# A change to a kernel

A Trainium2 kernel in raw Bass. Each change is traced through the code before it is run; then its result is given, and at the end why.

## The inputs

From the reference program:

~~~python
D_MODEL = 1024
BATCH = 1
SEQ = 512
DEPTH = 2
D_MIX = D_MODEL
HG_HEADS = 4
HG_DK = 128
HG_DV = 128
HG_W = HG_HEADS * HG_DV
HG_CHUNK = 64
NSA_HEADS = 8
NSA_KV_HEADS = 2
NSA_DH = 64
NSA_G = NSA_HEADS // NSA_KV_HEADS
NSA_W = NSA_HEADS * NSA_DH
KV_W = NSA_KV_HEADS * NSA_DH
CMP_BLOCK = 32
CMP_STRIDE = 16
CMP_HIDDEN = 128
SLC_BLOCK = 64
SLC_TOPK = 16
SLC_Q_BLOCK = 64
WINDOW = 512
Q_BLOCK = 128
FORCE_SCORE = 1e4
ROPE_THETA = 500000.0
ROPE_DIM = NSA_DH // 4
PLE_DIM = 256
RMS_EPS = 1e-6
IN_SPLITS = (HG_W,) * 5 + (NSA_W,) + (KV_W,) * 6 + (3 * NSA_HEADS, NSA_W)
IN_COLS = 5 * HG_W + NSA_W + 6 * KV_W + 3 * NSA_HEADS + NSA_W
N_MIXERS = 3
MEM_LEN = 256
DA_HEADS = 8
DA_HEAD_DIM = 64
DA_QBLOCK = 128
ROPE_THETA_2 = 10000.0
POOL_WINDOWS = (2, 4, 8, 16)
POOL_GROUPS = len(POOL_WINDOWS)
POOL_GROUP_DIM = D_MODEL // POOL_GROUPS
RET_HEADS = 4
RET_QK_DIM = D_MODEL // RET_HEADS
RET_V_DIM = 2 * RET_QK_DIM
RET_CHUNK = 128
XA_HEADS = 4
D_FF = 2816
LN_EPS = 1e-5
def setup_inputs(seed=0):
    out = dict(first_inputs(seed))
    for name, value in second_inputs(seed + 1).items():
        if name != "x":
            out[name + "_2"] = value
    return out
def setup_inputs(seed=0):
    import zlib
    import numpy as np
    out = dict(_drawn_inputs(seed))
    spreads = {}
    factors = {'norm_g': 2.875,
     'hgrn_onorm_g': 6.525,
     'nsa_qnorm_g': 8.0,
     'nsa_knorm_g': 8.0,
     'cmp_pe': 6.379,
     'ple_norm_g': 7.566,
     'da_lam_k_2': 2.735,
     'da_subln_g_2': 23.909,
     'pool_b_2': 4.067,
     'pool_scale_2': 25.389}
    for name, (base, spread) in spreads.items():
        noise = np.random.default_rng([zlib.crc32(name.encode()), seed]).standard_normal(out[name].shape)
        drawn = base * np.exp(spread * noise) if base else spread * noise
        out[name] = __import__('jax').numpy.asarray(drawn.astype(out[name].dtype))
    for name, factor in factors.items():
        out[name] = (out[name] * factor).astype(out[name].dtype)
    return out
~~~

## The kernel

This version passes the check below. Parts that the changes do not touch are left out, as marked.

~~~python
from contextlib import ExitStack
import numpy as np
import concourse.bass as bass
from concourse import mybir
P = 128
T = 512
TT = T // P
D = 1024
KC = D // P
DEPTH = 2
NF = 22
MEM = 256
# ... lines 13 to 28 left out
RING = 4
TAIL = 3
RMS_EPS = 1e-6
LN_EPS = 1e-5
ALPHA = (2 * DEPTH) ** 0.25
# ... lines 34 to 50 left out
CC, NCONST = columns([("mean", P), ("ident", P), ("block", P), ("e64", 32), ("e128", 32), ("rot", P)])
COUNTS = {
    "sumsq": dict(sq=KC, s2=KC - 2),
    "rms": dict(stat=1, act_stat=1, var=1, v=KC, xh=KC, xl=KC),
    "ln": dict(stat=2, act_stat=2, var=1, v=KC, xh=KC, xl=KC, hn=KC),
    "split": dict(xh=KC, xl=KC),
    "front": dict(slab=36, prod=36, took=2, ev_a=ACT_TOOK[-1], ev_v=DVE_TOOK[-1], kk=8, blocks=32, cmp_p=5, cmp_a=5,
                  cmp_v=3, lvl_k=4 * (LEVELS - 2), lvl_v=4 * LEVELS, lvl_p=4 * LEVELS, lbs=2, ax=12, hpv=4, ob=4,
# ... lines 59 to 68 stand in the diff
    "da_norm": dict(gst=8, gsq=8, gvar=1, gact=1, grs=1, gbc=8, gused=8),
    "xa_project": dict(slab=24, prod=16, took=10),
    "xa": dict(qk=16, ex=16, mx=16, pn=16, tr=16, pt=16, pv=4, oe=8),
    "xa_rest": dict(slab=8, prod=4, took=4),
    "pool": dict(slab=16, prod=12, took=6, pl=KC, plp=4, plz=KC, ple=KC, r=KC, sq=KC, s2=KC - 2),
    "split_memory": dict(msplit=2),
}
def plan():
    order = [("sumsq", 0, 0)]
    for l in range(DEPTH):
        order += [("rms", l, 0), ("front", l, 0), ("nsa", l, 0), ("split", l, 0), ("w_out", l, 0),
# ... lines 80 to 92 left out
    for kind, layer, which in order:
        add = dict(COUNTS[kind])
# ... lines 95 to 104 left out
        before = stages[-1]["kind"] if stages else None
        stages.append(dict(kind=kind, layer=layer, which=which, before=before, pooled=before == "pool",
                           own_sq=before in ("sumsq", "pg", "pool"), **now))
# ... lines 108 to 110 left out
class Steps:
    def __init__(self, eng, sem):
        self.eng, self.sem, self.n, self.reg = eng, sem, 0, None
    def __call__(self, ins):
        ins.then_inc(self.sem, 1)
# ... lines 116 to 128 left out
def program(nc, x_t, slabs, prm1, prm2, consts, rope, masks, cmp_tab, spread, causal, w1, pp_w, p_t,
            pool_w, mem_t, positions, out):
    f32, f32r, bf16, i32 = mybir.dt.float32, mybir.dt.float32r, mybir.dt.bfloat16, mybir.dt.int32
    A, F, AX = mybir.AluOpType, mybir.ActivationFunctionType, mybir.AxisListType.X
    stages, total = plan()
    n_slabs = total["slab"]
    assert n_slabs == slabs.shape[0] and n_slabs % 4 == 0, (n_slabs, slabs.shape)
    ctx = ExitStack()
    with ctx:
# ... lines 138 to 156 left out
        sq = keep("sq", [P, 2, T])
        s12 = keep("s12", [P, 2, T])
        s1, s2 = s12[:, 0, :], s12[:, 1, :]
# ... lines 160 to 174 left out
        xh, xl = keep("xh", [P, KC, T], f32r), keep("xl", [P, KC, T], f32r)
# ... lines 176 to 225 left out
        bank = [ctx.enter_context(nc.psum_tensor(f"bank{i}", [P, T], f32)) for i in range(8)]
        mean_m = cst[:, CC["mean"]:CC["mean"] + P]
# ... lines 228 to 240 left out
            return 0 if j % 2 == 0 else 6
        def stat_banks(st):
            if st["pooled"]:
                return bank[2][:], bank[3][:], bank[6][:]
            if st["kind"] == "ln":
# ... lines 246 to 253 stand in the diff
            m = 2 ** (lv - 2)
            nb = T // (2 * m)
            tot = proj[:, HF + hd, :] if m == 1 else (tot_a if lv % 2 else tot_b)[:, hd, 0:2 * nb]
            q = proj[:, HQ + hd, :].rearrange("p (b two m) -> p b two m", two=2, m=m)[:, :, 1, :]
            k = hk[:, hd, :].rearrange("p (b two m) -> p b two m", two=2, m=m)[:, :, 0, :]
# ... lines 259 to 264 left out
        w_high, w_low = sem("w_high"), sem("w_low")
        prod = sem("prod")
        took_a, took_v = sem("took_a"), sem("took_v")
# ... lines 268 to 272 left out
        S = {k: sem("s_" + k) for k in total if k not in ("slab", "prod", "took")}
# ... lines 274 to 276 left out
        def _(sp):
# ... lines 278 to 284 left out
            with sp.Fori(1, n_slabs // RING) as i:
                for n in range(RING):
                    sp.wait_ge(w_low, i * RING + (n - RING + 1))
# ... lines 288 to 295 left out
        def _(pool):
            def low(n, i=None):
                pool.wait_ge(w_high, n + 1 if i is None else i * RING + (n + 1))
                nc.gpsimd.tensor_tensor(wl[:, n % RING, :], raw[:, n % RING, :], wh[:, n % RING, :], A.subtract
                                        ).then_inc(w_low, 1)
            def lows(first, count):
                with pool.Fori(0, count // RING) as i:
                    for n in range(RING):
                        low(first + n, i)
                for n in range(count // RING * RING, count):
                    low(first + n)
            def norm(st):
                for c in range(KC):
                    pool.wait_ge(S["xh"], st["xh"] + c + 1)
                    if st["kind"] == "ln":
# ... lines 311 to 316 stand in the diff
                for c in range(1, KC):
                    nc.gpsimd.tensor_tensor(h[:, c, :], h[:, c, :], s1, A.subtract).then_inc(centred, 1)
            def cosines(st, n, ready, x, table):
                for j in range(n):
# ... lines 321 to 324 left out
                    nc.gpsimd.tensor_tensor(sq[:, j % 2, :], x(j), table[:, 0, :], A.mult).then_inc(S["xcos"], 1)
# ... lines 326 to 372 left out
            lows(0, RING)
            for st, after in zip(stages, stages[1:] + [total]):
                if st["kind"] in ("rms", "ln") and after["xh"] > st["xh"]:
                    norm(st)
                elif st is stages[-1]:
                    centre_last(st)
                elif st["kind"] == "front":
                    front(st)
                elif st["kind"] == "nsa":
                    nsa(st)
# ... lines 383 to 388 stand in the diff
        def _(pe):
            def passes(dst, high_l, low_l, high_r, low_r, first, last):
                w = dst.shape[1]
                cut = w // 2 if w == T else w
                parts = [slice(a, a + cut) for a in range(0, w, cut)]
                for n, c in enumerate(parts):
                    nc.tensor.matmul(dst[:, c], high_l, high_r[:, c], start=first and n == 0, stop=False)
                for c in parts:
                    nc.tensor.matmul(dst[:, c], high_l, low_r[:, c], start=False, stop=False)
                for n, c in enumerate(parts):
                    out = nc.tensor.matmul(dst[:, c], low_l, high_r[:, c], start=False,
                                           stop=last and n == len(parts) - 1)
                return out
            def tile_of(n, j):
                return wh[:, n % RING, j * P:(j + 1) * P], wl[:, n % RING, j * P:(j + 1) * P]
# ... lines 404 to 412 left out
            def pair(slab, kind, act_h, act_l, w, high_in=None, low_in=None):
                banks = [bank[2 * kind + o][:, 0:w] for o in range(2)]
                for k in range(KC if low_in is None else KC + 1):
                    if low_in is None:
                        if high_in is not None:
                            high_in(k)
                        for o in range(2):
                            a, b = tile_of(slab + o, k)
                            last = passes(banks[o], a, b, act_h[:, k, :], act_l[:, k, :], k == 0, k == KC - 1)
                        continue
                    if k < KC:
                        high_in(k)
                        for o in range(2):
                            a, b = tile_of(slab + o, k)
                            part(banks[o], ((a, act_h[:, k, :]), (b, act_h[:, k, :])), k == 0, False)
                    if k:
                        low_in(k - 1)
                        for o in range(2):
                            a, _ = tile_of(slab + o, k - 1)
                            last = part(banks[o], ((a, act_l[:, k - 1, :]),), False, k == KC)
                return last
            def products(st, slab, ticket, step, pairs, split_base, act_h=xh, act_l=xl, w=T, resumed=False):
                if not resumed:
                    pe.wait_ge(took_a, ticket)
                    pe.wait_ge(took_v, ticket)
                def high_in(k):
                    pe.wait_ge(S["xh"], split_base + k + 1)
                def low_in(k):
                    pe.wait_ge(S["xl"], split_base + k + 1)
                def two(i):
                    for j in range(2):
                        pe.wait_ge(w_low, i * 4 + (slab + 2 * j + 2))
                        if ticket + j > 0:
                            pe.wait_ge(took_a, i * 2 + (ticket + j - 1))
                            pe.wait_ge(took_v, i * 2 + (ticket + j - 1))
                        two_steps = (high_in, low_in) if split_base is not None and j == 0 else ()
                        pair(slab + 2 * j, j, act_h, act_l, w, *two_steps).then_inc(prod, 1)
                if pairs == 2:
                    two(0)
                else:
                    with pe.Fori(0, pairs // 2) as i:
                        two(i)
            def token_major(slab, ticket, banks, act_h, act_l, tiles, w, split_base):
                pe.wait_ge(took_a, ticket)
                pe.wait_ge(took_v, ticket)
                for s in range(4):
                    pe.wait_ge(w_low, slab + s + 1)
# ... lines 460 to 463 left out
                    for c, low in steps:
                        if split_base is not None:
                            pe.wait_ge(S["xl" if low else "xh"], split_base + c + 1)
                        k = c % 2
                        b_h, b_l = wh[:, n, k * 512:k * 512 + w], wl[:, n, k * 512:k * 512 + w]
                        for t in range(tiles):
                            ts = slice(t * P, (t + 1) * P)
                            terms = ((act_l[:, c, ts], b_h),) if low else ((act_h[:, c, ts], b_h), (act_h[:, c, ts], b_l))
                            last = part(bank[banks + t][:, 0:w], terms, c == 0 and not low, c == KC - 1 and low)
                    last.then_inc(prod, 1)
            def rms(st):
                if st["pooled"]:
                    return
                b_mean, b_sq, _ = stat_banks(st)
                if st["kind"] == "ln":
                    pe.wait_ge(S["s1"], st["s1"])
                    nc.tensor.matmul(b_mean, mean_m, s1, start=True, stop=False)
# ... lines 481 to 492 stand in the diff
                    pe.wait_ge(side_in, 16 * (3 + 3 * st["layer"]))
# ... lines 494 to 500 stand in the diff
                    pe.wait_ge(S["sq"], st["sq"] - (1 if st["own_sq"] and o == 0 else 0))
                    if o and st["took"]:
                        pe.wait_ge(took_a, st["took"])
                    last = nc.tensor.matmul(b_sq, mean_m, sq[:, o, :], start=False, stop=(o == 1))
                last.then_inc(S["stat"], 1)
            def front(st):
                token_major(st["slab"], st["took"], 4, xh, xl, TT, T, st["xl"] - KC)
                token_major(st["slab"] + 4, st["took"], 0, xh, xl, TT, VG, None)
                chunk0 = st["slab"] + 8
                def chunk(j, ks):
                    if ks[0] == 0:
                        pe.wait_ge(w_low, chunk0 + j + 1)
                        if j == 0:
                            pe.wait_ge(took_a, st["took"] + 1)
                            pe.wait_ge(took_v, st["took"] + 1)
# ... lines 516 to 588 left out
                pe.wait_ge(took_a, st["took"] + 2)
                pe.wait_ge(took_v, st["took"] + 2)
# ... lines 591 to 677 left out
            def nsa(st):
# ... lines 679 to 722 left out
                for u in range(UNITS):
# ... lines 724 to 735 left out
                        turn(u, i)
                    if u:
                        values_unit(u - 1)
                    if more:
                        score_step(u + 1, 2)
# ... lines 741 to 747 stand in the diff
                                            pin[:, k, :], start=(k == 0), stop=(k == 1))
                return last
            def pg(st):
                pe.wait_ge(took_a, st["took"])
                pe.wait_ge(took_v, st["took"])
                for o in range(2):
                    embed(1, o)
                for j in range(4):
                    pe.wait_ge(w_low, st["slab"] + 2 * j + 2)
                    if j >= 2:
                        pe.wait_ge(took_v, st["took"] + j - 1)
                        pe.wait_ge(took_a, st["took"] + j - 1)
                    two_steps = (lambda k: pe.wait_ge(S["xh"], st["xh"] - KC + k + 1),
                                 lambda k: pe.wait_ge(S["xl"], st["xl"] - KC + k + 1)) if j == 0 else ()
# ... lines 762 to 771 left out
            def ffn_out(st):
                def one(slab, k_h, k_l, first):
                    for o in (4, 5, 6, 7, 0, 1, 2, 3):
                        if first and o < 4 and o % 2 == 0:
                            pe.wait_ge(took_a, st["took"] - 1 + o // 2)
                            pe.wait_ge(took_v, st["took"] - 1 + o // 2)
                        a, b = tile_of(slab, o)
                        last = passes(bank[o][:], a, b, k_h, k_l, first, False)
                    last.then_inc(prod, 1)
                for k in range(TAIL):
                    pe.wait_ge(w_low, st["slab"] + k + 1)
                    pe.wait_ge(S["hl"], st["hl"] - NF + k + 1)
                    one(st["slab"] + k, hh[:, k, :], hl[:, k, :], k == 0)
                with pe.Fori(0, (NF - 2 * TAIL) // 4) as i:
                    for n in range(TAIL, TAIL + 4):
                        pe.wait_ge(w_low, i * 4 + (st["slab"] + n + 1))
                        pe.wait_ge(S["hl"], i * 4 + (st["hl"] - NF + n + 1))
                        one(st["slab"] + n, flat(hh[:, bass.ds(i * 4 + n, 1), :]), flat(hl[:, bass.ds(i * 4 + n, 1), :]),
                            False)
                pe.wait_ge(w_low, st["slab"] + NF)
                pe.wait_ge(S["hl"], st["hl"])
                for o in range(KC):
# ... lines 794 to 800 stand in the diff
                pe.wait_ge(took_v, st["took"])
                for j in range(KC):
                    pe.wait_ge(w_low, st["slab"] + 2 * j + 2)
                    if j >= 2:
                        pe.wait_ge(S["rin"], st["rin"] + 2 * (j - 2) + 2)
                        pe.wait_ge(S["rcp"], st["rcp"] + 2 * (j - 2) + 2)
                    steps = (lambda k: pe.wait_ge(S["xh"], st["xh"] - KC + k + 1),
                             lambda k: pe.wait_ge(S["xl"], st["xl"] - KC + k + 1)) if j == 0 else ()
                    pair(st["slab"] + 2 * j, j % 2, xh, xl, T, *steps).then_inc(prod, 1)
                token_major(st["slab"] + 16, st["took"], 4, xh, xl, TT, T, None)
                pe.wait_ge(S["rin"], st["rin"] + 16)
                pe.wait_ge(S["rcp"], st["rcp"] + 16)
                token_major(st["slab"] + 20, st["took"], 0, xh, xl, TT, T, None)
            def da(st):
                pe.wait_ge(took_a, st["took"])
                pe.wait_ge(took_v, st["took"])
                pe.wait_ge(S["dp_v"], st["dp_v"])
                nc.tensor.matmul(bank[6][:, 0:2], mean_m, lam[:, 0:2], start=True, stop=True).then_inc(S["dp_p"], 1)
# ... lines 819 to 873 left out
            def xa(st):
                tiles_left = 0 if st["layer"] else 2
                pe.wait_ge(took_a, st["took"] - tiles_left)
                pe.wait_ge(took_v, st["took"] - tiles_left)
# ... lines 878 to 906 left out
            def pool_mix(st):
                pe.wait_ge(S["msplit"], st["msplit"])
                pe.wait_ge(took_a, st["took"])
                pe.wait_ge(took_v, st["took"])
                def keys_pair(j):
                    pe.wait_ge(w_low, st["slab"] + 2 * j + 2)
                    if j >= 2:
                        pe.wait_ge(took_a, st["took"] + j - 1)
                        pe.wait_ge(took_v, st["took"] + j - 1)
                    pair(st["slab"] + 2 * j, j % 2, mh, ml, MEM).then_inc(prod, 1)
# ... lines 917 to 930 left out
                pe.wait_ge(took_a, st["took"] + 3)
                pe.wait_ge(took_v, st["took"] + 3)
# ... lines 933 to 935 left out
                pe.wait_ge(took_a, st["took"] + 4)
                pe.wait_ge(took_v, st["took"] + 4)
                def statistics(c):
                    pe.wait_ge(S["r"], st["r"] + c + 1)
                    first = nc.tensor.matmul(bank[2][:], mean_m, h[:, c, :], start=(c == 0), stop=(c == KC - 1))
                    pe.wait_ge(S["sq"], st["sq"] + c + 1)
                    second = nc.tensor.matmul(bank[3][:], mean_m, sq[:, c % 2, :], start=(c == 0), stop=(c == KC - 1))
                    if c == KC - 1:
                        first.then_inc(S["stat"], 1)
                        second.then_inc(S["stat"], 1)
                    elif c < KC - 2:
                        second.then_inc(S["s2"], 1)
# ... lines 948 to 968 left out
        def _(act):
            step = Steps(act, act_steps)
            table = nc.scalar.preload_act_table
            def high(n, slab=None):
                if isinstance(n, int):
                    if n >= n_slabs:
                        return
                    act.wait_ge(raw_in[n % RING], 16 * (n // RING + 1))
                    slot = n % RING
                else:
                    i, at = n
                    act.wait_ge(raw_in[at % RING], i * 16 + 16 * (at // RING + 1))
                    slot = at % RING
                nc.scalar.copy(wh[:, slot, :], raw[:, slot, :]).then_inc(w_high, 1)
            def squares(st, c):
                act.wait_ge(S["r"], st["r"] + c + 1)
                if c >= 2:
                    act.wait_ge(S["s2"], st["s2"] + c - 1)
                nc.scalar.activation(sq[:, c % 2, :], h[:, c, :], F.Square).then_inc(S["sq"], 1)
            def sumsq(st):
                for c in range(KC):
                    act.wait_ge(x_in[c], 16)
                    if c >= 2:
                        act.wait_ge(S["s2"], st["s2"] + c - 1)
                    nc.scalar.activation(sq[:, c % 2, :], h[:, c, :], F.Square).then_inc(S["sq"], 1)
            def pair_squares(st, j):
                for c in (2 * j, 2 * j + 1):
                    if c % 2:
# ... lines 997 to 1006 stand in the diff
                high(st["slab"] + 2 * j + RING + 1)
                for o in range(2):
                    nc.scalar.copy(xk[:, 2 * j + o, :], bank[2 * (j % 2) + o][:, 0:MEM]).then_inc(took_v if o else took_a, 1)
            def norm(st):
                last_one = st["kind"] == "ln" and (st["layer"], st["which"]) == (1, 3)
                b_mean, b_var, b_y = stat_banks(st)
                act.wait_ge(S["stat"], st["stat"] + 1)
                if (st["kind"], st["layer"], st["which"]) == ("ln", 0, 0):
                    act.dma_start(dpos[:], positions.broadcast_to([P, T])).then_inc(block2_in, 16)
                    act.dma_start(dspr[:], spread).then_inc(block2_in, 16)
# ... lines 1017 to 1025 stand in the diff
                    act.wait_ge(S["v"], st["v"] + c + 1)
                    v = tb[:, c % 2, :]
                    if st["kind"] == "rms":
                        nc.scalar.copy(xh[:, c, :], v).then_inc(S["xh"], 1)
                    else:
                        b = par(COL2, "ln_b", (st["layer"] * 4 + st["which"]) * KC + c)
                        if last_one:
                            nc.scalar.activation(h[:, c, :], v, F.Identity, bias=b).then_inc(final, 1)
                        elif (st["layer"], st["which"]) == (1, 0):
                            nc.scalar.activation(h[:, c, :], v, F.Identity, bias=b).then_inc(S["hn"], 1)
                        else:
                            nc.scalar.activation(xh[:, c, :], v, F.Identity, bias=b).then_inc(S["xh"], 1)
                            nc.scalar.activation(h[:, c, :], v, F.Identity, bias=b).then_inc(S["hn"], 1)
            def split(st):
                if st["which"] == 0:
                    act.wait_ge(S["pv"], st["pv"] - 1)
                    for c in range(KC):
# ... lines 1043 to 1046 left out
                        nc.scalar.copy(xh[:, c, :], proj[:, (HGO if c < 4 else NZ - 4) + c, :]).then_inc(S["xh"], 1)
                elif st["which"] == 1:
                    for c in range(KC):
                        act.wait_ge(S["r"], st["r"] - KC + c + 1)
                        nc.scalar.copy(xh[:, c, :], h[:, c, :]).then_inc(S["xh"], 1)
# ... lines 1052 to 1054 left out
                else:
                    for c in range(KC):
                        act.wait_ge(S["oe"], st["oe"] - KC + c + 1)
                        nc.scalar.copy(xh[:, c, :], xq[:, c, :]).then_inc(S["xh"], 1)
            def copy_pairs(st, slab, ticket, step0, pairs, dst, w=T):
                def two(i):
                    for j in range(2):
                        act.wait_ge(prod, i * 2 + (step0 + j + 1))
                        high((i, slab + 2 * j + RING))
                        high((i, slab + 2 * j + RING + 1))
                        nc.scalar.copy(flat(dst[:, bass.ds(i * 4 + 2 * j, 1), :]), bank[2 * j][:, 0:w]
                                       ).then_inc(took_a, 1)
                with act.Fori(0, pairs // 2) as i:
                    two(i)
            def copy_tiles(slab, step0, banks, tiles, dst, w):
                for s in range(4):
                    act.wait_ge(prod, step0 + s + 1)
# ... lines 1072 to 1076 left out
                last.then_inc(took_a, 1)
            def front(st):
                act.wait_ge(S["xl"], st["xl"])
                act.wait_ge(S["v"], st["v"])
                act.dma_start(w1v[:], w1[st["layer"], 1]).then_inc(side_in, 16)
                copy_tiles(st["slab"], st["prod"], 4, TT, vt[:], T)
                copy_tiles(st["slab"] + 4, st["prod"] + 4, 0, TT, vgt[:], VG)
# ... lines 1084 to 1110 left out
                def square(at, j, ap):
                    if j >= 2:
                        act.wait_ge(S["gst"], st["gst"] + at + j - 1)
                    nc.scalar.activation(sq[:, j % 2, :], ap, F.Square).then_inc(S["gsq"], 1)
# ... lines 1115 to 1204 left out
                nc.scalar.activation(tb[0:16, 0, :], s2[0:16, :], F.Abs_reciprocal_sqrt).then_inc(S["gact"], 1)
# ... lines 1206 to 1212 left out
            def group_rstd(st):
                table(F.Abs_reciprocal_sqrt)
                act.wait_ge(S["gvar"], st["gvar"] + 1)
                nc.scalar.activation(sg[0:16, 0, :], s2[0:16, :], F.Abs_reciprocal_sqrt).then_inc(S["gact"], 1)
            def group_squares(st, chunks):
                for j, ap in enumerate(chunks):
                    if j >= 2:
                        act.wait_ge(S["gst"], st["gst"] + j - 1)
                    nc.scalar.activation(sq[:, j % 2, :], ap, F.Square).then_inc(S["gsq"], 1)
# ... lines 1222 to 1268 left out
            def w_out(st):
                table(F.Abs_reciprocal_sqrt)
                for j in range(4):
                    act.wait_ge(prod, st["prod"] + j + 1)
                    high(st["slab"] + 2 * j + RING)
# ... lines 1274 to 1280 stand in the diff
                    if j < 3:
                        act.wait_ge(prod, st["prod"] + j + 1)
                        high(st["slab"] + 2 * j + RING)
                        high(st["slab"] + 2 * j + RING + 1)
                    else:
                        act.wait_ge(S["gates"], st["gates"] + 1)
                    if j:
                        act.wait_ge(took_v, st["took"] + j)
                    step(nc.scalar.activation(sg[:, 0, :], bank[gates_home(j)][:], F.Sigmoid))
                    nc.scalar.activation(sg[:, 1, :], bank[gates_home(j) + 1][:], F.Sigmoid).then_inc(took_a, 1)
                    if st["layer"] == 0:
                        if j == 3:
                            table(F.Abs_reciprocal_sqrt)
                            high(st["slab"] + 2 * j + RING)
# ... lines 1295 to 1301 left out
            def ffn_in(st):
                table(F.Silu)
                def two(i):
                    for j in range(2):
                        act.wait_ge(prod, i * 2 + (st["prod"] + j + 1))
                        nc.scalar.activation(sg[:, j, :], bank[2 * j][:], F.Silu).then_inc(took_a, 1)
                        high((i, st["slab"] + 2 * j + RING))
                        high((i, st["slab"] + 2 * j + RING + 1))
                        act.wait_ge(took_v, i * 2 + (st["took"] + j + 1))
                        nc.scalar.copy(flat(hh[:, bass.ds(i * 2 + j, 1), :]), tb[:, j, :]).then_inc(S["hh"], 1)
                with act.Fori(0, NF // 2) as i:
                    two(i)
            def ffn_out(st):
                table(F.Abs_reciprocal_sqrt)
                with act.Fori(0, (NF - 2 * TAIL) // 4) as i:
                    for n in range(4):
                        act.wait_ge(prod, i * 4 + (st["prod"] + n + 1))
                        high((i, st["slab"] + n + RING))
                for k in range(NF - 2 * TAIL, NF - TAIL):
                    act.wait_ge(prod, st["prod"] + k + 1)
# ... lines 1322 to 1331 stand in the diff
                nc.scalar.activation(drop[:, 1, :], tb[:, 0, :], F.Sin).then_inc(S["dp_a"], 1)
                act.wait_ge(S["dp_v"], st["dp_v"] + 3)
                nc.scalar.activation(drop[:, 0, :], tb[:, 1, :], F.Sin).then_inc(S["dp_a"], 1)
            def da_project(st):
# ... lines 1336 to 1352 left out
                    copy_tiles(st["slab"] + 16 + 4 * half, st["prod"] + 8 + 4 * half, 4 - 4 * half, TT,
                               dv[:, :, 512 * half:512 * half + 512], T)
# ... lines 1355 to 1394 left out
            def da_norm(st):
# ... lines 1396 to 1398 left out
                for c in range(KC):
                    act.wait_ge(S["gused"], st["gused"] + c + 1)
                    nc.scalar.copy(xh[:, c, :], dq[:, c, :]).then_inc(S["xh"], 1)
# ... lines 1402 to 1405 left out
                    copy_tiles(st["slab"] + 16 + 4 * half, st["prod"] + 8 + 4 * half, 4 + 2 * half, MT,
                               xv[:, :, 512 * half:512 * half + 512], T)
            def xa(st):
                table(F.Exp)
                def one(u, t):
                    exp(st, u, t, 1.0 / 16, xpa[:, u % 2, t, :], MEM)
# ... lines 1412 to 1422 left out
            def pool_mix(st):
# ... lines 1424 to 1454 left out
                def values_half(half):
                    for t in range(MT):
                        nc.scalar.copy(xv[:, t, half * T:half * T + T], bank[4 + t][:]).then_inc(took_v if t else took_a, 1)
# ... lines 1458 to 1483 left out
            does = dict(rms=norm, ln=norm, split=split, front=front, nsa=nsa, w_out=w_out, pg=pg, ffn_in=ffn_in,
                        ffn_out=ffn_out, da_prep=da_prep, da_project=da_project, da=da, da_norm=da_norm,
                        xa_project=xa_project, xa=xa, pool=pool_mix, xa_rest=xa_rest, split_memory=split_memory)
            for st in stages[1:]:
                if st["kind"] in does:
                    if st["kind"] == "ln" and (st["layer"], st["which"]) == (1, 0):
                        act.dma_start(pside[:], pool_w).then_inc(side_in, 16)
                    does[st["kind"]](st)
        @blk.vector
        def _(dve):
            step = Steps(dve, dve_steps)
            V = nc.vector
            def newton(y, var, tmp, dst):
# ... lines 1497 to 1513 stand in the diff
                dve.wait_ge(S["xh"], st["xh"] + c + 1)
                V.tensor_tensor(xl[:, c, :], src, xh[:, c, :], A.subtract).then_inc(S["xl"], 1)
                dve.wait_ge(S["xl"], st["xl"] + c + 1)
            def norm(st):
                ln = st["kind"] == "ln"
                last_one = ln and (st["layer"], st["which"]) == (1, 3)
                unsplit = ln and (st["layer"], st["which"]) == (1, 0)
                var, (b_mean, b_var, b_y) = sq[:, 0, :], stat_banks(st)
                if ln:
                    if (st["layer"], st["which"]) == (0, 0):
                        dve.wait_ge(side_in, 16 * 7)
                    eps = LN_EPS * (4 if st["which"] in (0, 3) else 1)
                    dve.wait_ge(S["act_stat"], st["act_stat"] + 1)
                    if last_one:
                        V.tensor_copy(s1, b_mean).then_inc(mean_kept, 1)
                    dve.wait_ge(S["stat"], st["stat"] + 2)
                    step(V.tensor_tensor(b_var, b_var, sg[:, 0, :], A.subtract))
                    V.tensor_scalar(var, b_var, 0.0, eps, A.max, A.add).then_inc(S["var"], 1)
                    step(V.tensor_tensor(sg[:, 0, :], h[:, 0, :], b_mean, A.subtract))
                    dve.wait_ge(S["act_stat"], st["act_stat"] + 2)
                else:
                    dve.wait_ge(S["stat"], st["stat"] + 1)
                    V.tensor_scalar(var, b_var, RMS_EPS, None, A.add).then_inc(S["var"], 1)
# ... lines 1537 to 1541 left out
                for c in range(KC):
# ... lines 1543 to 1551 left out
                    else:
                        g = par(COL1, "norm_g" if st["which"] == 0 else "ple_g", st["layer"] * KC + c)
                        src = h[:, c, :]
                        if c >= 2:
                            dve.wait_ge(S["xl"], st["xl"] + c - 1)
# ... lines 1557 to 1561 left out
                elif not last_one:
                    dve.wait_ge(S["xl"], st["xl"] + KC)
# ... lines 1564 to 1566 left out
            def copy_pairs(step0, pairs, dst, w=T):
                with dve.Fori(0, pairs // 2) as i:
                    for j in range(2):
                        dve.wait_ge(prod, i * 2 + (step0 + j + 1))
                        V.tensor_copy(flat(dst[:, bass.ds(i * 4 + 2 * j + 1, 1), :]), bank[2 * j + 1][:, 0:w]
                                      ).then_inc(took_v, 1)
            def copy_tiles(step0, banks, tiles, dst, w):
                dve.wait_ge(prod, step0 + 4)
# ... lines 1575 to 1578 left out
                last.then_inc(took_v, 1)
            def group_rstd(st, n, eps):
                dve.wait_ge(S["gst"], st["gst"] + n)
                V.tensor_scalar(s2[0:16, :], bank[0][0:16, :], eps, None, A.add).then_inc(S["gvar"], 1)
                dve.wait_ge(S["gvar"], st["gvar"] + 1)
                dve.wait_ge(S["gact"], st["gact"] + 1)
                newton(sg[0:16, 0, :], s2[0:16, :], sg[0:16, 1, :], s1[0:16, :]).then_inc(S["grs"], 1)
            def front(st):
                copy_tiles(st["prod"], 4, TT, vt[:], T)
                copy_tiles(st["prod"] + 4, 0, TT, vgt[:], VG)
# ... lines 1589 to 1591 left out
                def rows_var(nth, n):
                    dve.wait_ge(S["gst"], st["gst"] + n)
                    V.tensor_scalar(s2[0:16, :], bank[6][0:16, :], RMS_EPS, None, A.add).then_inc(S["gvar"], 1)
                def rows_rstd(nth, w):
                    dve.wait_ge(S["gvar"], st["gvar"] + nth + 1)
                    dve.wait_ge(S["gact"], st["gact"] + nth + 1)
                    newton(w[0:16, 0, :], s2[0:16, :], w[0:16, 1, :], s1[0:16, :]).then_inc(S["grs"], 1)
# ... lines 1599 to 1664 left out
                def turn(j):
# ... lines 1666 to 1669 left out
                    if j < 4:
                        V.tensor_tensor(proj[:, HQ + j, :], x, m, A.add).then_inc(S["roped"], 1)
# ... lines 1672 to 1719 left out
            def nsa(st):
# ... lines 1721 to 1757 left out
                for u in range(UNITS):
                    peaks(u + 1, 0)
                    weigh(u, 2)
                    peaks(u + 1, 1)
                    weigh(u + 1, 0)
                    peaks(u + 1, 2)
                    weigh(u + 1, 1)
# ... lines 1765 to 1810 stand in the diff
                        if st["layer"]:
                            for c in range(KC - 2):
                                lower(st, c, h[:, c, :])
                        dve.wait_ge(prod, st["prod"] + 4)
                    step(V.tensor_tensor(tb[:, 0, :], sg[:, 0, :], bank[embed_home(j)][:], A.mult))
                    V.tensor_tensor(tb[:, 1, :], sg[:, 1, :], bank[embed_home(j) + 1][:], A.mult).then_inc(took_v, 1)
                    dve.wait_ge(took_v, st["took"] + j + 1)
                    for o in range(2):
                        c = 2 * j + o
                        V.tensor_tensor(h[:, c, :], h[:, c, :], tb[:, o, :], A.add).then_inc(S["r"], 1)
                    if st["layer"]:
                        dve.wait_ge(S["r"], st["r"] + 2 * j + 2)
                        continue
                    for o in range(2):
                        add_squares(st, 2 * j + o, S["sq"], st["sq"] + 2 * j + o + 1)
            def ffn_in(st):
                with dve.Fori(0, NF // 2) as i:
                    for j in range(2):
                        dve.wait_ge(took_a, i * 2 + (st["took"] + j + 1))
                        V.tensor_tensor(tb[:, j, :], sg[:, j, :], bank[2 * j + 1][:], A.mult).then_inc(took_v, 1)
# ... lines 1831 to 1856 left out
            def da_project(st):
# ... lines 1858 to 1863 left out
                def roped(j, o):
# ... lines 1865 to 1867 left out
                    V.tensor_tensor(home(c), home(c), turning(j, o), A.add).then_inc(S["roped"], 1)
# ... lines 1869 to 1877 left out
                    copy_tiles(st["prod"] + 8 + 4 * half, 4 - 4 * half, TT, dv[:, :, 512 * half:512 * half + 512], T)
            def da(st):
# ... lines 1880 to 1889 left out
                def mix(u, i):
# ... lines 1891 to 1901 left out
                    for t in STEPS[i]:
                        e, p0, p1 = entry(t, 1), da_cols(u, 0, t), da_cols(u, 1, t)
                        V.scalar_tensor_tensor(out=p1, in0=p1, scalar=small[:, 3, u % 2, e:e + 1], in1=p0, op0=A.mult,
                                               op1=A.add).then_inc(S["pn"], 1)
# ... lines 1906 to 1934 left out
                    copy_tiles(st["prod"] + 8 + 4 * half, 4 + 2 * half, MT, xv[:, :, 512 * half:512 * half + 512], T)
# ... lines 1936 to 1994 left out
            does = dict(sumsq=sumsq, rms=norm, ln=norm, split=split, front=front, nsa=nsa, w_out=w_out, pg=pg, ffn_in=ffn_in,
                        ffn_out=ffn_out, da_prep=da_prep, da_project=da_project, da=da,
# ... lines 1997 to 2038 left out
    return dict(consts=consts, rope=rope, masks=masks, cmp_tab=cmp_tab, spread=spread.reshape(16, 8 * P),
                causal=causal, inv=inv2[np.arange(P) % 32][:, None],
                cnt=np.tile(cnt.reshape(1, 64), (P, 1)))
# ... lines 2042 to 2145 left out
~~~

## The check

Each version is built for the chip and then run in the instruction-level simulator with its race detector on. The run must end, and the outputs must be finite and agree with the reference within bounds. A version can fail by a data race, a semaphore race, a deadlock, NaN or inf, wrong values, a read of memory that it has not written, or a refusal by the build. The simulator fills memory that was never written with NaN and refuses most reads of bytes that still belong to an earlier tile.

## Change 1, to the kernel above

~~~diff
--- before.py
+++ after.py
@@ -59,10 +59,10 @@
                   gst=10, gsq=10, gvar=2, gact=2, grs=2, gbc=10, gused=10, rot=6, roped=6, xcos=6,
                   sil=1, ca_p=1, ca_v=2, ca_a=4, ca_t=1),
     "nsa": dict(qk=24, ex=64, mx=24, pn=24, tr=48, pt=48, pv=8, oe=4, yg=4, yh=4),
-    "w_out": dict(slab=8, prod=4, took=4, r=KC // 2, sq=KC // 2, s2=KC - 2, s1=1, e2=1),
+    "w_out": dict(slab=8, prod=5, took=4, r=KC // 2, sq=KC // 2, s2=KC - 1, s1=KC - 2),
     "pg": dict(slab=8, prod=4, took=4, gates=1, r=KC, sq=KC, s2=KC - 2),
     "ffn_in": dict(slab=2 * NF, prod=NF, took=NF, hh=NF, hv=NF, hl=NF),
-    "ffn_out": dict(slab=NF, prod=NF - TAIL + 4, took=4, r=KC // 2, sq=KC // 2, s2=KC - 2, s1=1, e2=1),
+    "ffn_out": dict(slab=NF, prod=NF - TAIL + 5, took=4, r=KC // 2, sq=KC // 2, s2=KC - 1, s1=KC - 2),
     "da_project": dict(slab=24, prod=16, took=2, rin=16, rcp=16, roped=16),
     "da_prep": dict(dp_v=3, dp_a=3, dp_p=1),
     "da": dict(qk=24, ex=64, mx=24, pn=32, tr=32, pt=32, pv=8, oe=8),
@@ -246,8 +246,8 @@
                 return bank[4][:], bank[5][:], bank[6][:]
             v = 0 if st["which"] == 0 else 4
             return None, bank[v][:], bank[v + 1][:]
-        def last_even_square(kind):
-            return bank[0 if kind == "ffn_out" else 7][:]
+        def square_home(kind, c):
+            return sq[:, 1, :] if c == KC - 1 else bank[(0 if kind == "ffn_out" else 6) + c % 2][:]
         def cat(ap, n):
             return ap.rearrange("p (m o) -> p m o", o=1).broadcast_to([P, ap.shape[1], n])
         def level(lv, hd):
@@ -311,6 +311,35 @@
                         pool.wait_ge(S["hn"], st["hn"] + c + 1)
                     nc.gpsimd.tensor_tensor(xl[:, c, :], h[:, c, :] if st["kind"] == "ln" else tb[:, c % 2, :],
                                             xh[:, c, :], A.subtract).then_inc(S["xl"], 1)
+            def sums(st, j):
+                for c in (2 * j, 2 * j + 1):
+                    if c == KC - 1:
+                        return
+                    if c % 2:
+                        pool.wait_ge(took_v, st["took"] + j + 1)
+                    else:
+                        pool.wait_ge(S["r"], st["r"] + j + 1)
+                    if c == 0:
+                        continue
+                    if c > 1:
+                        pool.wait_ge(S["s1"], st["s1"] + c - 1)
+                    nc.gpsimd.tensor_tensor(s1, h[:, 0, :] if c == 1 else s1, h[:, c, :], A.add).then_inc(S["s1"], 1)
+            def w_out(st):
+                for j in range(4):
+                    if j < 3:
+                        low(st["slab"] + 2 * j + RING)
+                        low(st["slab"] + 2 * j + RING + 1)
+                    else:
+                        low(st["slab"] + 2 * j + RING)
+                    if st["which"]:
+                        sums(st, j)
+                low(st["slab"] + 7 + RING)
+            def ffn_out(st, n):
+                lows(st["slab"] + RING, min(NF - TAIL, n))
+                for j in range(4):
+                    sums(st, j)
+                for k in range(NF - TAIL, n):
+                    low(st["slab"] + k + RING)
             def centre_last(st):
                 pool.wait_ge(mean_kept, 1)
                 pool.wait_ge(S["stat"], st["stat"] + 2)
@@ -383,6 +412,10 @@
                 elif st["kind"] == "split_memory":
                     pool.wait_ge(S["msplit"], st["msplit"] + 1)
                     nc.gpsimd.tensor_tensor(ml[:], xm[:], mh[:], A.subtract).then_inc(S["msplit"], 1)
+                elif st["kind"] == "w_out":
+                    w_out(st)
+                elif st["kind"] == "ffn_out":
+                    ffn_out(st, min(NF, n_slabs - st["slab"] - RING))
                 elif after["slab"] > st["slab"]:
                     lows(st["slab"] + RING, min(after["slab"] + RING, n_slabs) - st["slab"] - RING)
         @blk.tensor
@@ -481,12 +514,8 @@
                 pe.wait_ge(S["s2"], st["s2"])
                 nc.tensor.matmul(b_sq, mean_m, s2, start=True, stop=False)
                 if st["kind"] == "ln":
-                    for c in (KC - 2, KC - 1):
-                        pe.wait_ge(S["r"], st["r"])
-                        if c == KC - 1:
-                            pe.wait_ge(took_v, st["took"])
-                        last = nc.tensor.matmul(b_mean, mean_m, h[:, c, :], start=False, stop=(c == KC - 1))
-                    last.then_inc(S["stat"], 1)
+                    pe.wait_ge(took_v, st["took"])
+                    nc.tensor.matmul(b_mean, mean_m, h[:, KC - 1, :], start=False, stop=True).then_inc(S["stat"], 1)
                 if st["kind"] == "rms" and st["which"] == 1:
                     pe.wait_ge(took_a, st["took"] - 1)
                     pe.wait_ge(took_v, st["took"] - 1)
@@ -494,7 +523,7 @@
                     embed(0, 0)
                     embed(0, 1)
                 if not st["own_sq"]:
-                    pe.wait_ge(S["e2"], st["e2"])
+                    pe.wait_ge(took_a, st["took"])
                     nc.tensor.matmul(b_sq, mean_m, sq[:, 1, :], start=False, stop=True).then_inc(S["stat"], 1)
                     return
                 for o in range(2):
@@ -741,7 +770,19 @@
                     turn(u, 5)
                 values_unit(UNITS - 1)
             def w_out(st):
-                products(st, st["slab"], st["took"], st["prod"], 4, st["xl"] - KC)
+                products(st, st["slab"], st["took"], st["prod"], 2, st["xl"] - KC)
+                for j in (2, 3):
+                    pe.wait_ge(w_low, st["slab"] + 2 * j + 2)
+                    pe.wait_ge(took_a, st["took"] + j - 1)
+                    pe.wait_ge(took_v, st["took"] + j - 1)
+                    if j == 2:
+                        pair(st["slab"] + 4, 0, xh, xl, T).then_inc(prod, 1)
+                        continue
+                    for o in range(2):
+                        for k in range(KC):
+                            a, b = tile_of(st["slab"] + 6 + o, k)
+                            last = passes(bank[2 + o][:], a, b, xh[:, k, :], xl[:, k, :], k == 0, k == KC - 1)
+                        last.then_inc(prod, 1)
             def embed(j, o):
                 for k in range(2):
                     last = nc.tensor.matmul(bank[embed_home(j) + o][:], side[:, 2 * (2 * j + o) + k, :],
@@ -794,7 +835,7 @@
                     for k in range(NF - TAIL, NF):
                         a, b = tile_of(st["slab"] + k, o)
                         last = passes(bank[o][:], a, b, hh[:, k, :], hl[:, k, :], False, k == NF - 1)
-                    if o % 2:
+                    if o % 2 or o == KC - 2:
                         last.then_inc(prod, 1)
             def da_project(st):
                 pe.wait_ge(took_a, st["took"])
@@ -997,10 +1038,13 @@
                         act.wait_ge(took_v, st["took"] + j + 1)
                     else:
                         act.wait_ge(S["r"], st["r"] + j + 1)
-                    if c >= 2:
+                    if 2 <= c < KC - 1:
                         act.wait_ge(S["s2"], st["s2"] + c - 1)
-                    nc.scalar.activation(last_even_square(st["kind"]) if c == KC - 2 else sq[:, c % 2, :], h[:, c, :],
+                    nc.scalar.activation(square_home(st["kind"], c), h[:, c, :],
                                          F.Square).then_inc(took_a if c % 2 else S["sq"], 1)
+                    if c == KC - 2 and st["kind"] == "ffn_out":
+                        act.wait_ge(prod, st["prod"] + NF - TAIL + 5)
+                        high(st["slab"] + NF - TAIL + RING)
             def memory_pair(st, j):
                 act.wait_ge(prod, st["prod"] + j + 1)
                 high(st["slab"] + 2 * j + RING)
@@ -1017,9 +1061,14 @@
                 if st["kind"] == "ln":
                     nc.scalar.activation(sg[:, 0, :], b_mean, F.Square).then_inc(S["act_stat"], 1)
                 if st["before"] == "ffn_out":
+                    high(st["slab"] - 2 + RING)
+                elif st["before"] == "w_out" and st["kind"] == "ln":
+                    act.wait_ge(prod, st["prod"])
                     high(st["slab"] - 1 + RING)
                 act.wait_ge(S["var"], st["var"] + 1)
                 nc.scalar.activation(b_y, sq[:, 0, :], F.Abs_reciprocal_sqrt).then_inc(S["act_stat"], 1)
+                if st["before"] == "ffn_out":
+                    high(st["slab"] - 1 + RING)
                 for c in range(KC):
                     if (st["kind"], st["layer"], st["which"]) == ("ln", 1, 0) and c in (2, 6):
                         memory_pair(st, 0 if c == 2 else 1)
@@ -1274,7 +1323,9 @@
                     if j < 3:
                         high(st["slab"] + 2 * j + RING + 1)
                     pair_squares(st, j)
-                high(st["slab"] + 7 + RING)
+                if st["which"] == 0:
+                    act.wait_ge(prod, st["prod"] + 5)
+                    high(st["slab"] + 7 + RING)
             def pg(st):
                 table(F.Sigmoid)
                 for j in range(4):
@@ -1322,10 +1373,7 @@
                     high(st["slab"] + k + RING)
                 for j in range(4):
                     act.wait_ge(prod, st["prod"] + NF - TAIL + j + 1)
-                    if j == 3:
-                        high(st["slab"] + NF - TAIL + RING)
                     pair_squares(st, j)
-                high(st["slab"] + NF - TAIL + RING + 1)
             def da_prep(st):
                 table(F.Sin)
                 act.wait_ge(S["dp_v"], st["dp_v"] + 2)
@@ -1497,17 +1545,13 @@
                 step(V.scalar_tensor_tensor(out=tmp, in0=y, scalar=-0.5, in1=y, op0=A.mult, op1=A.mult))
                 step(V.tensor_tensor(tmp, tmp, var, A.mult))
                 return V.scalar_tensor_tensor(out=dst, in0=tmp, scalar=1.5, in1=y, op0=A.add, op1=A.mult)
-            def clear_sums(ln):
-                step(V.memset(s2, 0.0))
-                if ln:
-                    step(V.memset(s1, 0.0))
             def add_squares(st, c, sem_, value):
                 dve.wait_ge(sem_, value)
                 if c < KC - 2:
                     V.tensor_tensor(s2, s2, sq[:, c % 2, :], A.add).then_inc(S["s2"], 1)
                     dve.wait_ge(S["s2"], st["s2"] + c + 1)
             def sumsq(st):
-                clear_sums(False)
+                step(V.memset(s2, 0.0))
                 for c in range(KC):
                     add_squares(st, c, S["sq"], st["sq"] + c + 1)
             def lower(st, c, src):
@@ -1765,46 +1809,38 @@
                     if u >= 2 and u % 2 == 0:
                         out_pair(u // 2 - 1)
                 out_pair(3)
-            def residual(st, j, a, banks, ln):
-                for o in range(2):
-                    c = 2 * j + o
-                    ins = V.scalar_tensor_tensor(out=h[:, c, :], in0=h[:, c, :], scalar=a, in1=bank[banks + o][:],
-                                                 op0=A.mult, op1=A.add)
-                    if o:
-                        ins.then_inc(took_v, 1)
-                        dve.wait_ge(took_v, st["took"] + j + 1)
+            def residual(st, j, a, banks, step0):
+                def one(c, b):
+                    return V.scalar_tensor_tensor(out=h[:, c, :], in0=h[:, c, :], scalar=a, in1=b, op0=A.mult, op1=A.add)
+                def squares(c):
+                    if c % 2:
+                        dve.wait_ge(took_a, st["took"] + j + 1)
                     else:
-                        ins.then_inc(S["r"], 1)
-                        dve.wait_ge(S["r"], st["r"] + j + 1)
+                        dve.wait_ge(S["sq"], st["sq"] + j + 1)
+                    V.tensor_tensor(s2, s2, square_home(st["kind"], c), A.add).then_inc(S["s2"], 1)
+                    dve.wait_ge(S["s2"], st["s2"] + c + 1)
+                dve.wait_ge(prod, step0 + j + 1)
+                one(2 * j, bank[banks][:]).then_inc(S["r"], 1)
+                dve.wait_ge(S["r"], st["r"] + j + 1)
                 if j == 3:
-                    dve.wait_ge(S["sq"], st["sq"] + 4)
-                    dve.wait_ge(took_a, st["took"] + 4)
-                    V.tensor_tensor(sq[:, 1, :], last_even_square(st["kind"]), sq[:, 1, :], A.add).then_inc(S["e2"], 1)
-                    return
-                if ln:
-                    for o in range(2):
-                        ins = V.tensor_tensor(s1, s1, h[:, 2 * j + o, :], A.add)
-                        if j == 2 and o:
-                            ins.then_inc(S["s1"], 1)
-                            dve.wait_ge(S["s1"], st["s1"] + 1)
-                        else:
-                            step(ins)
-                add_squares(st, 2 * j, S["sq"], st["sq"] + j + 1)
-                add_squares(st, 2 * j + 1, took_a, st["took"] + j + 1)
+                    squares(KC - 2)
+                    dve.wait_ge(prod, step0 + 5)
+                one(2 * j + 1, bank[banks + 1][:]).then_inc(took_v, 1)
+                dve.wait_ge(took_v, st["took"] + j + 1)
+                if j < 3:
+                    squares(2 * j)
+                    squares(2 * j + 1)
             def w_out(st):
-                ln = st["which"] > 0
-                clear_sums(ln)
+                step(V.memset(s2, 0.0))
                 for j in range(4):
-                    dve.wait_ge(prod, st["prod"] + j + 1)
-                    residual(st, j, ALPHA if ln else 1.0, 2 * (j % 2), ln)
+                    residual(st, j, ALPHA if st["which"] else 1.0, 2 * (j % 2), st["prod"])
             def ffn_out(st):
-                clear_sums(True)
+                step(V.memset(s2, 0.0))
                 for j in range(4):
-                    dve.wait_ge(prod, st["prod"] + NF - TAIL + j + 1)
-                    residual(st, j, 2 * ALPHA, 2 * j, True)
+                    residual(st, j, 2 * ALPHA, 2 * j, st["prod"] + NF - TAIL)
             def pg(st):
                 if st["layer"] == 0:
-                    clear_sums(False)
+                    step(V.memset(s2, 0.0))
                 for j in range(4):
                     dve.wait_ge(took_a, st["took"] + j + 1)
                     if j == 3:
~~~

### Trace

**Step 1. Hunks in order.**
- COUNTS: `w_out` has prod 5, s2 7, s1 6; `ffn_out` has prod NF-TAIL+5 = 24, s2 7, s1 6; `e2` is gone.
- `square_home`: squares 0..6 go to banks 6/7 (w_out) or 0/1 (ffn_out), square 7 to `sq[:,1]`.
- Pool: new `sums`, `w_out`, `ffn_out`, plus their dispatch; they touch h, s1, wl, w_low.
- PE stats: s1, s2, h[7], then `sq[:,1]` after `took_a`.
- PE `w_out`: two pairs through `products`, then j=2, then j=3 split by bank. `ffn_out` adds a prod increment after o=6.
- ACT: `pair_squares` waits and target; `high` calls move into `pair_squares` and `norm`.
- DVE: `clear_sums` removed, `residual` rewritten.

**Step 2. Does prod match its counts?** In w_out, `products(..., 2, ...)` runs `two(0)`, giving +1 and +2. j=2 gives +3; bank 2 gives +4, bank 3 gives +5. Total 5. In ffn_out, `one` runs 3 + 16 = 19 times, then `if o % 2 or o == KC - 2` fires for o = 1, 3, 5, 6, 7. Total 24. DVE waits `step0 + j + 1`: 1, 2, 3, 4, then `step0 + 5` for chunk 7. Chunk 6 reads bank 2 (w_out) or bank 6 (ffn_out), complete at +4, while PE writes bank 3 or bank 7. The banks differ.

**Step 3. s2 chain.** DVE `squares` runs for c = 0..5 in j<3 and for c=6 in j=3: seven increments, last wait st+7. ACT c=2 waits s2 ≥ 1, meaning square 0 has been read, then overwrites the same bank. c=3 waits 2, c=6 waits 5 (square 4 read). Square 7 goes to `sq[:,1]`, which no other square of the stage uses, so dropping its s2 wait removes nothing needed. The `sq` semaphore gets c = 0, 2, 4, 6, four in all, and `took_a` gets c = 1, 3, 5, 7, four in all. Both match.

**Step 4. Can the square banks collide?** In ffn_out, ACT writes bank 0 for c=0 after `S["r"]` +1, when DVE has finished reading it; DVE then reads bank 1. ACT writes bank 1 only after took_v +1. PE finished banks 0 and 1 before prod +20, and its final loop only advances through o. Later ACT writes to 0/1 meet DVE reads of 2..7 or of the other square bank. In w_out, products use 0..3 and squares 6/7. Earlier PE writes to 6/7 precede prod +1, and earlier DVE reads precede `r` +1 on its FIFO. ACT writes are fp32, and `s2 + square` has one PSUM tensor input, so both operands are legal.

**Step 5. Do the next users of 6/7 or 0/1 wait?** The ln after w_out has b_y = bank 6, written by ACT after `var`, itself behind stat +2 and therefore behind DVE's square reads. In rms which 1, `embed` waits took-1 on both tickets. The header of `embed_home` is left out; the pacing fits banks 0/1, whose last reader, residual c=5, precedes took_v +3. Then `pg` and `pool_mix` wait for full took_v, and `squares(KC - 2)` is issued before chunk 7's `then_inc(took_v)`. That read is therefore done.

**Step 6. Pool sums.** For c=0 Pool waits r+1 and continues. c=1 waits took_v+1 and writes s1 = h0+h1, so the deleted memset is not missed. c=2 waits s1+1, c=6 waits s1+5, and c=7 returns. Six increments match `s1=KC - 2`. Each dependent Pool instruction waits on the preceding one's semaphore. PE waits full s1, multiplies s1 (h0..h6), then h7 after took_v: each chunk is counted once.

**Step 7. Does Pool's s1 write overrun an earlier reader?** Earlier PE readers of s1 (the group broadcasts) precede w_out's prod, which precedes r. DVE's own earlier writes of s1, in `group_rstd` and `rows_rstd`, precede r on DVE. Later, DVE rewrites s1 in `norm` after stat +1 (the final mean copy). The first stat is attached to a matmul after the one reading s1, and the Trainium skill's TensorE page states that matmuls complete in program order. Pool's h reads finish before s1 is full, ahead of any LN rewrite of h.

**Step 8. which == 0.** Pool skips `sums`, so s1 gets nothing although COUNTS lists 6. The passing code had the same shape: `ln` false never incremented s1 while COUNTS had s1=1. An adjustment must therefore sit in left-out lines 95–104; whether it is by key or by value is unseen, and so is any use of `e2` there.

**Step 9. Weight ring, w_out.** `high(slab+6+4)` needs slab+6 consumed: the o=0 loop uses `tile_of(slab+6)` and prod +4 follows; ACT has waited j+1 = 4. `high(slab+7+4)` waits prod+5 for which 0, or `act.wait_ge(prod, st["prod"])` in the ln, where st is past w_out. `slab - 1 + RING` is the same index. This needs ln to follow w_out directly; the plan lines are left out. Pool lows are relative 4..9, 10, then 11, the same order as the highs.

**Step 10. Weight ring, ffn_out.** Slabs 19..21 are consumed only at prod +24. ACT waits for that after square 6, then performs high(23); norm performs `slab-2+4` = 24 and `slab-1+4` = 25. Pool does 19 lows, sums, then k = 19, 20, 21. In a final ffn_out n is 18: `min` gives 18 lows, the tail range is empty, and `high` returns early.

**Step 11. Is there a wait cycle?** PE j=3 in w_out needs took +2, from squares and residuals of j=1, and w_low slab+8, from Pool's j=1 lows. Those follow sums(0), needing only r+1 and took_v+1. DVE's square 6 needs ACT c=6, which needs s2+5, done in j=2. ACT then waits prod +24 in ffn_out; PE's remaining bank 7 work needs no ACT progress. In the ln, ACT's prod wait is already satisfied by stat. High 24 precedes the `var` wait and needs no Pool result beyond its raw slab, whose SP load waits for an earlier low; Pool reaches that after sums(3), which needs DVE only. No cycle appears.

**Step 12. Final statistic.** s2 holds squares 0..6. PE adds `sq[:,1]` after full `took_a`, which ACT's square 7 alone completes; `own_sq` is false after w_out and ffn_out. DVE's `var = sq[:,0]` comes after stat. `sumsq` and `pg` in layer 0 keep a memset of s2.

**Step 13. Weighing.** No printed line leaves an access open. The riskiest new access is Pool writing s1 and handing it to PE, closed by `pe.wait_ge(S["s1"], st["s1"])` together with the r/took_v waits. The residual doubts are the left-out plan lines (the s1 adjustment, and what directly follows w_out). The forecast is a pass.

Verdict before the run: it passes the check (chance of passing: 84 in 100).

### Result

The version passed the check. It also gave the right result on a Trainium2 chip.

## Why change 1 passed

A near version deadlocked:

~~~text
DeadlockException: Deadlock detected!
simulate(): machine quiescent with 36 timeline(s) still parked — deadlock:
  core 0 I-115: parked on SemWait { wait: SyncWait { sync_type: semaphore, id: 115, ant_name: Some("final"), wait_mode: sem_ge_imm, wait_value: Some(1), wait_reg: None }, receive_overhead_ns: 0 }
  core 0 I-1335: parked on SemWait { wait: SyncWait { sync_type: semaphore, id: 104, ant_name: Some("w_high"), wait_mode: sem_ge_imm, wait_value: Some(465), wait_reg: None }, receive_overhead_ns: 35 }
[cut]
~~~

From that version to this one:

~~~diff
--- before.py
+++ after.py
@@ -336,5 +336,5 @@
                 low(st["slab"] + 7 + RING)
             def ffn_out(st, n):
-                lows(st["slab"] + RING, NF - TAIL)
+                lows(st["slab"] + RING, min(NF - TAIL, n))
                 for j in range(4):
                     sums(st, j)
~~~

The easiest place to break was the end of the weight stream. Before the change, Pool took its last lows from `min(after["slab"] + RING, n_slabs) - st["slab"] - RING`, which is capped. The new `ffn_out(st, n)` does a first block of `NF - TAIL` = 19 lows and needs its own cap.

The near version's second wait is `w_high` ≥ 465. In `low`, a wait of n + 1 = 465 means slab 464. ACT's `high` has `if n >= n_slabs: return`, so a count of 464 slabs (inferred from this wait) never raises `w_high` to 465. If the last `ffn_out` ends at 464, it starts at 442 and n = min(22, 464 - 442 - 4) = 18. Uncapped lows cover 446 to 464, one too many. Pool stays there and never reaches `sums`. PE likely then stops at `pe.wait_ge(S["s1"], st["s1"])`, and the wait on `final` is its consequence.

`min(NF - TAIL, n)` gives 18 lows, 446 to 463, and `range(NF - TAIL, n)` is empty. The deciding rule, one producer increment for every wait, comes from the code; the message supplies the number. Other handovers hold through `S["r"]`, `S["sq"]`, `S["s1"]`, `S["s2"]`, `took_a`, `took_v` and the split `prod` counts.

The trace in hindsight. The forecast was right. Step 10 decided the risk that the near version shows: `min` gives 18 lows, and the tail is empty. Its 18 assumed that the last stage ends at `n_slabs`; the message's 465 supports this.

Step 11 is false in "Pool reaches that after sums(3)". SP's load of relative slab 24 waits for the low of relative slab 20, and the first 19 lows cover 4 to 22, so Pool does it before any `sums`. No cycle arises.

Step 5 closes on issue order ahead of chunk 7's `then_inc(took_v)`; `dve.wait_ge(S["s2"], st["s2"] + c + 1)`, with c = 6, also completes the read before chunk 7.

Steps 5, 8 and 9 rested on left-out lines (`embed_home`, the `s1` adjustment, what follows `w_out`). The pass settles these doubts for the check.

To carry over. When a prefetch loop over a shared stream is split into blocks around other work, recount each block for the last stage, where the producer stops at the stream's end: every consumer wait must name an item that the producer still signals.
